# A change to a kernel

A Trainium2 kernel in Tile. Each change is traced through the code before it is run; then its result is given, and at the end why.

## The inputs

From the reference program:

~~~python
D_MODEL = 1024
BATCH = 1
SEQ = 512
DEPTH = 2
CHUNK = 128
N_MIXERS = 2
N_SGU_LAYERS = (DEPTH + 1) // 2
N_RET_LAYERS = DEPTH // 2
EPS = 1e-6
SGU_WIDTH = D_MODEL
SGU_GROUPS = 8
SGU_GROUP_DIM = SGU_WIDTH // SGU_GROUPS
RET_HEADS = 4
RET_QK_DIM = D_MODEL // RET_HEADS
RET_V_DIM = 2 * D_MODEL // RET_HEADS
RET_QK_WIDTH = RET_HEADS * RET_QK_DIM
RET_V_WIDTH = RET_HEADS * RET_V_DIM
RET_IN_WIDTH = 2 * RET_QK_WIDTH + 2 * RET_V_WIDTH
ROPE_BASE = 10000.0
FFN_HIDDEN = -(-8 * D_MODEL // (3 * 256)) * 256
kernel_name = "hybrid_sgu_retention_trunk"
_drawn_inputs = setup_inputs
def setup_inputs(seed: int = 0) -> dict:
    key = jax.random.key(seed)
    ks = jax.random.split(key, 16)
    f32 = jnp.float32
    def nrm(k, shape, scale):
        return jax.random.normal(k, shape, f32) * scale
    na, nb = N_SGU_LAYERS, N_RET_LAYERS
    x = jax.random.normal(ks[0], (BATCH, SEQ, D_MODEL), f32)
    positions = jnp.broadcast_to(jnp.arange(SEQ, dtype=jnp.int32), (BATCH, SEQ))
    return {
        "x": x,
        "positions": positions,
        "mix_norm_g": 1.0 + nrm(ks[1], (DEPTH, D_MODEL), 0.02),
        "ffn_norm_g": 1.0 + nrm(ks[2], (DEPTH, D_MODEL), 0.02),
        "final_norm_g": 1.0 + nrm(ks[3], (D_MODEL,), 0.02),
        "sgu_w_in": nrm(ks[4], (na, D_MODEL, 2 * SGU_WIDTH), D_MODEL ** -0.5),
        "sgu_w_s": nrm(ks[5], (na, SGU_GROUPS, CHUNK, CHUNK), CHUNK ** -0.5),
        "sgu_b_s": 1.0 + nrm(ks[6], (na, SGU_GROUPS, CHUNK), 0.02),
        "sgu_ln_g": 1.0 + nrm(ks[7], (na, SGU_WIDTH), 0.02),
        "sgu_ln_b": nrm(ks[8], (na, SGU_WIDTH), 0.02),
        "sgu_w_out": nrm(ks[9], (na, SGU_WIDTH, D_MODEL), SGU_WIDTH ** -0.5),
        "ret_w_in": nrm(ks[10], (nb, D_MODEL, RET_IN_WIDTH), D_MODEL ** -0.5),
        "ret_gn_g": 1.0 + nrm(ks[11], (nb, RET_V_WIDTH), 0.02),
        "ret_w_out": nrm(ks[12], (nb, RET_V_WIDTH, D_MODEL), RET_V_WIDTH ** -0.5),
        "ffn_w_gu": nrm(ks[13], (DEPTH, D_MODEL, 2 * FFN_HIDDEN), D_MODEL ** -0.5),
        "ffn_w_down": nrm(ks[14], (DEPTH, FFN_HIDDEN, D_MODEL), FFN_HIDDEN ** -0.5),
    }
def setup_inputs(seed=0):
    import zlib
    import numpy as np
    out = dict(_drawn_inputs(seed))
    spreads = {}
    factors = {'ffn_norm_g': 2.939,
     'final_norm_g': 3.003,
     'sgu_b_s': 3.881,
     'sgu_ln_g': 5.808,
     'sgu_ln_b': 6.458,
     'ret_gn_g': 7.015}
    for name, (base, spread) in spreads.items():
        noise = np.random.default_rng([zlib.crc32(name.encode()), seed]).standard_normal(out[name].shape)
        drawn = base * np.exp(spread * noise) if base else spread * noise
        out[name] = __import__('jax').numpy.asarray(drawn.astype(out[name].dtype))
    for name, factor in factors.items():
        out[name] = (out[name] * factor).astype(out[name].dtype)
    return out
~~~

## The kernel

This version passes the check below. Parts that the changes do not touch are left out, as marked.

~~~python
from contextlib import ExitStack
import concourse.bass as bass
import concourse.tile as tile
from concourse import mybir
from concourse.masks import make_identity
from concourse._compat import with_exitstack
F32 = mybir.dt.float32
F32R = mybir.dt.float32r
I32 = mybir.dt.int32
AF = mybir.ActivationFunctionType
ALU = mybir.AluOpType
PSUM = bass.MemoryType.PSUM
P = 128
T = 512
D = 1024
# ... lines 16 to 29 left out
N_GEN = 38
N_TMP = 5
# ... lines 32 to 34 left out
def inv2pi_parts():
    parts, rest, bit = [], INV2PI_EXACT, 14
    for _ in range(5):
        whole = rest >> (EXACT_BITS - bit)
        parts.append(float(whole) * 2.0 ** -bit)
        rest -= whole << (EXACT_BITS - bit)
        bit += 12
    return parts
EXACT_BITS = 96
INV2PI_EXACT = 0x28BE60DB9391054A7F09D5F4
from contextlib import nullcontext
class Job:
    def __init__(self, run, steps=(), work=True):
        self.run, self.steps, self.work = run, list(steps), work
class Chain:
    going = []
    def __init__(self, *steps):
        self.steps = list(steps)
        self.step()
        Chain.going.append(self)
    def step(self):
        if self.steps:
            self.steps.pop(0)()
    def finish(self):
        while self.steps:
            self.step()
    @staticmethod
    def all_step():
        going, Chain.going = Chain.going, []
        for c in going:
            c.step()
        Chain.going = [c for c in going + Chain.going if c.steps]
def pipeline(jobs):
    weighted = [j for j in jobs if j.steps]
    leads = sorted({n for j in weighted for n, _ in j.steps})
    at = dict.fromkeys(leads, 0)
    done = 0
    for job in jobs:
        for n in leads if done else leads[::-1]:
            while at[n] < min(len(weighted), done + n):
                for m, step in weighted[at[n]].steps:
                    if m == n:
                        step()
                at[n] += 1
        if job.steps:
            done += 1
# ... lines 81 to 97 stand in the diff
        return gen.tile(list(shape), dtype, tag="g", name=name)
    def XT(name, shape=(P, KD, T)):
        return xp.tile(list(shape), F32R, tag="x", name=name)
    def TMP(name):
        return tmp.tile([P, T], F32, tag="t", name=name)
    ps_free = [0, 1, 2, 3]
    ps_held = []
    def PS(name, shape=(P, 2, T)):
        s = ps_free.pop(0)
        t = psp.tile(list(shape), F32, tag=f"ps{s}", name=name)
        ps_held.append((t, s))
        return t
    def done(*tiles):
        for t in tiles:
            i = next(i for i, (u, _) in enumerate(ps_held) if u is t)
            ps_free.append(ps_held.pop(i)[1])
    def f32(t):
        return t.bitcast(F32)
    jobs = []
    def then(fn, work=False):
        jobs.append(Job(fn, work=work))
    late = []
    def late_one():
# ... lines 121 to 127 stand in the diff
    nc.gpsimd.memset(eps, EPS)
    onesr = const.tile([P, P], F32R, name="onesr")
    nc.vector.tensor_copy(onesr, ones)
    nc.scalar.activation(const.tile([P, 1], F32, name="first"), ones[:, 0:1], AF.Gelu_apprx_tanh)
    wake = PS("wake")
    for _ in range(WAKE):
        nc.tensor.matmul(wake[:, 0, 0:P], ones, ones, start=True, stop=True)
    done(wake)
    rows_in = {}
    def load_rows(queue, name, *srcs):
        n = sum(w.shape[0] * w.shape[1] for w in srcs) // P
        rows_in[name] = const.tile([n, P], F32, name=f"{name}_rows")
        r = 0
        for w in srcs:
            k = w.shape[0] * w.shape[1] // P
            queue.dma_start(rows_in[name][r:r + k], w.rearrange("l (m p) -> (l m) p", p=P))
            r += k
    def rows_to_cols(name):
        n = rows_in[name].shape[0]
        ps = PS(f"{name}_ps")
        nc.tensor.transpose(ps[:, 0, 0:n], rows_in[name], ident[0:n, 0:n])
        cols = const.tile([P, n], F32, name=f"{name}_cols")
        nc.vector.tensor_copy(cols, ps[:, 0, 0:n])
        done(ps)
        return lambda m: cols[:, m:m + 1]
    def fetch_tile(name, w, k0, nk, slices):
        wr = G(f"wr_{name}")
        c = 0
        for c0, n in slices:
            src = w[k0 * P:(k0 + nk) * P, c0:c0 + n].rearrange("(a p) n -> p a n", p=P)
            nc.sync.dma_start(wr[:, 0:nk, c:c + n], src)
            c += n
        return wr
    def halves(src, name, nk=2, cols=None, shape=(P, 2, T)):
        wh, wl = G(f"wh_{name}", F32R, shape), G(f"wl_{name}", F32R, shape)
        h, l, s = wh[:, 0:nk, :], wl[:, 0:nk, :], src[:, 0:nk, :]
        def high():
            if cols is None:
                nc.scalar.activation(h, s, AF.Copy)
            else:
                for a in range(nk):
                    nc.scalar.activation(h[:, a, :], s[:, a, :], AF.Copy, scale=cols[a])
        def low():
            if cols is None:
# ... lines 172 to 176 left out
    class Weights:
        def __init__(self, name, w, k0, slices, col_of=None):
            self.name, self.w, self.k0, self.slices = name, w, k0, slices
            self.cols = None if col_of is None else [col_of(k0 + a) for a in range(2)]
# ... lines 181 to 192 left out
    X = xpool.tile([P, NC, D], F32, name="X")
    def project_t(name, w, slices, evac, col_of=None, halves=(), mid=None):
        ws = [Weights(f"{name}_{kp}", w, 2 * kp, slices, col_of) for kp in range(KD // 2)]
        ps = []
        def run(kp, t0, t1):
            if not ps:
                ps.extend(PS(f"ps_{name}_{i}") for i in range(2))
            for m in range(4):
                o = ps[m // 2][:, m % 2, t0:t1]
                for a in range(2):
                    k = 2 * kp + a
                    sl = slice(m * P, (m + 1) * P)
                    first = k == 0 and (t1 == T)
                    three(o, ws[kp].h[:, a, sl], ws[kp].l[:, a, sl], xn["h"][:, k, t0:t1], xn["l"][:, k, t0:t1],
                          first, k == KD - 1)
        for kp in range(KD // 2):
            if halves:
                jobs.append(ws[kp].job(lambda kp=kp: run(kp, H, T)))
                if kp in halves:
                    then(late_one)
            else:
                jobs.append(ws[kp].job(lambda kp=kp: run(kp, 0, T)))
            if mid and kp in mid:
                then(mid[kp])
        rest = []
        if halves:
            for kp in range(KD // 2):
                rest.append(Job(lambda kp=kp: run(kp, 0, H)))
                if mid and ("h", kp) in mid:
                    rest.append(Job(mid["h", kp], work=False))
        rest.append(Job(lambda: (evac(ps), done(*ps)), work=False))
# ... lines 224 to 226 left out
    def project_n(name, w, slices, evac, col_of=None):
# ... lines 228 to 234 left out
        for kp in range(KD // 2):
            jobs.append(ws[kp].job(lambda kp=kp: run(kp)))
        then(lambda: (evac(ps), done(*ps)))
# ... lines 238 to 243 left out
    ORDER = ("P1", "P7", "P6", "Q4", "P5", "P2", "P3")
    LATER = ("P1", "P7", "P6", "P2", "P5", "Q4", "P3")
    FIRST = ("P1", "P2", "P7", "P6", "P5", "Q4", "P3")
    SPREAD = ("P1", "P7", "P6", "P2", "Q4", "P5", "P3")
# ... lines 248 to 250 left out
    def seven(name, w, groups, c1, c2, A, evac, mid=None, look=3, turned=False, order=ORDER, dma=(), onto=(),
              tied=(), early=0, apart=False, behind=1, wide=T):
        behind = {"P6": 1 if order is ORDER else 2, "Q4": 2} if wide < T else {"Q4": behind} if "P6" in onto else {}
# ... lines 254 to 256 left out
        asks = [(p, g) for p in order for g in range(len(groups))]
# ... lines 258 to 264 left out
        def load(p, b, g, s, nk):
            raw[p, b, g, s] = G(f"wr_{name}_{p}{b}_{g}_{s}", F32, (P, per, wide))
            nc.sync.dma_start(raw[p, b, g, s][:, 0:nk, :], source(b, g, s, nk))
        def add(p, b, g, s, nk):
            nc.gpsimd.dma_start(raw[p, 0, g, s][:, 0:nk, :], source(b, g, s, nk), accum_op=ALU.add)
        def fetch(p, g, s, nk):
            bs = BLOCKS[p]
            def first():
                load(p, bs[0], g, s, nk)
                raw[p, 0, g, s] = raw[p, bs[0], g, s]
            def second(b):
                return lambda: load(p, b, g, s, nk)
            if p in dma:
                n = len(bs) - 1
                return [(ADD + STEP * (n - 1) + LOAD, first)] + [
                    (ADD + STEP * (n - 1 - i), lambda b=b: add(p, b, g, s, nk)) for i, b in enumerate(bs[1:])]
            if p in FROM:
                return [(FETCH, second("21"))] if p == "Q4" and p not in onto else []
            if p == "P5":
                return [(FETCH, first)]
            return [(FETCH, first)] + [(FETCH, second(b)) for b in bs[1:]]
        def prepare(p, g, s, nk):
            lows = {}
            def plus(a, b):
                a, b = raw[a][:, 0:nk, :], raw[b][:, 0:nk, :]
                nc.vector.tensor_tensor(a, a, b, ALU.add)
            def total():
# ... lines 292 to 295 left out
                elif p == "P5":
                    plus((p, 0, g, s), ("P1", "11", g, s))
                elif p == "P6" and p not in onto:
                    plus((p, 0, g, s), ("P1", "11", g, s))
                elif p == "Q4" and p not in onto:
                    plus((p, 0, g, s), (p, "21", g, s))
            def high():
                parts[p, g, s], high_, lows[0] = halves(raw[p, 0, g, s], f"{name}_{p}_{g}_{s}", nk, shape=(P, per, wide))
                high_()
            def low():
                lows[0]()
                for q in onto:
                    if FROM[q] == p:
                        add(p, BLOCKS[q][-1], g, s, nk)
            return ([] if p in dma else [(SUM, total)]) + [(HIGH, high), (PREP, low)]
# ... lines 311 to 315 left out
        def matmuls(p, g, s, nk, c):
# ... lines 317 to 320 left out
            first = p in opens and (g, s) == steps[0][0:2]
            last = p in closes and (g, s, nk) == steps[-1]
            if not turned:
                for a in range(nk):
                    mm = three(o[:, c, :], ah[:, s + a, cs], al[:, s + a, cs], wh[:, a, :], wl[:, a, :],
                               first and a == 0, last and a == nk - 1)
                return mm
            for m in range(2 * c, min(2 * c + 2, wide // P)):
                ms = slice(m * P, (m + 1) * P)
                for a in range(nk):
                    three(o[:, m, :], wh[:, a, ms], wl[:, a, ms], ah[:, s + a, :], al[:, s + a, :],
                          first and a == 0 and m == 2 * c, last and a == nk - 1)
        def run(i):
            p, (g, s, nk) = order[i // len(steps)], steps[i % len(steps)]
            if apart and p == "P3" and i % len(steps) == 0:
                acc.update({("W", c): PS(f"W{c}_{name}") for c in range(2)})
            elif p in opens and i % len(steps) == 0:
                acc[chain[p]] = PS(f"{chain[p]}_{name}", (P, wide // P, H) if turned else (P, 2, T))
            if s == 0:
                j = asks.index((p, g))
                for q in asks[j:j + (1 if order is FIRST and p in FIRST[:2] or tied and i == 0 else look)]:
                    A(*q, ask=True)
            n = i % len(steps)
            if p != order[-1]:
                for c in range(2):
                    with tc.issue_after(xn["turned"].ins) if (p, n) in tied and c == 0 else nullcontext():
# ... lines 347 to 351 left out
            elif n < len(steps) - by_chunk:
                for c in range(2):
                    matmuls(p, g, s, nk, c)
            elif n == len(steps) - 1:
                for c in range(2):
                    with tc.issue_after(mm.ins) if apart and c == 1 else nullcontext():
# ... lines 358 to 366 left out
        return [Job(lambda i=i: run(i), [(n + early - behind.get(p, 0), step) for n, step in fetch(p, *st_)]
                    + [(n - behind.get(p, 0), step) for n, step in prepare(p, *st_)])
                for i, (p, st_) in enumerate((p, st_) for p in order for st_ in steps)]
    def rows(k0, n):
        return [(list(range(k0, k0 + n // 2)), list(range(k0 + n // 2, k0 + n)))]
    def combos(name, quarter, sizes):
        made = {}
        sums = {}
        def new(n, g, dtype=F32):
            return G(f"{name}_{n}_{g}", dtype, (P, 4, H))[:, 0:sizes[g], :]
        def summed(n, g, a, b, op, dst=None):
            sums[n, g] = new(n, g) if dst is None else sums[dst, g]
            nc.vector.tensor_tensor(sums[n, g], a, b, op)
        def A(p, g, ask=False):
            if (p, g) not in made:
                sign = -1.0 if p in ("P5", "P3") else 1.0
                h, l = new(f"{p}h", g, F32R), new(f"{p}l", g, F32R)
# ... lines 384 to 387 left out
                def total():
                    if p == "P7":
                        summed("S3", g, quarter(g, 0, 0), quarter(g, 1, 0), ALU.subtract)
                    elif p == "P6":
                        summed("S1", g, quarter(g, 1, 0), quarter(g, 1, 1), ALU.subtract)
                        summed("S2", g, sums["S1", g], quarter(g, 0, 0), ALU.subtract)
                    elif p == "P3":
                        summed("S4", g, sums["S2", g], quarter(g, 0, 1), ALU.add, "S2")
                def high():
                    nc.scalar.activation(h, src(), AF.Copy, scale=sign)
# ... lines 398 to 402 left out
                made[p, g] = Chain(*([total] if p in ("P7", "P6", "P3") else []), high, low), (h, l)
            chain, hl = made[p, g]
            if not ask:
                chain.finish()
            return hl
        return A
    def into_x(name, w, groups, A, ready=None, mid=None, look=3, halves=(0, 1), apart=False):
        norm = chunk_norm(name, ready, with_gain if apart else None) if ready else None
# ... lines 411 to 415 left out
        def dma_plus(q, i, j, ps, sign):
            t = G(f"{q}_{name}")
            nc.scalar.activation(t, ps, AF.Copy, scale=sign)
            nc.gpsimd.dma_start(X[:, 2 * i:2 * i + 2, j * T:(j + 1) * T], t, accum_op=ALU.add)
        def evac(p, acc, c):
            if p == "P1" and by_dma:
                dma_plus("s1", 0, 0, acc["X"], 1.0)
            elif p == "P1":
                t, q = G(f"s1_{name}"), X[:, 2 * halves[0]:2 * halves[0] + 2, 0:T]
                Chain(lambda: nc.scalar.activation(t, acc["X"], AF.Copy), lambda: nc.vector.tensor_tensor(q, q, t, ALU.add))
            elif p == "P7" and by_dma:
                dma_plus("s7", 1, 1, acc["Y"], -1.0)
            elif p == "P7":
                plus(1, 1, acc["Y"], ALU.subtract)
            elif p == "P6":
                plus(1, 0, acc["X"], ALU.add)
            elif p in ("Q4", "P5"):
                j, ps, op = (0, acc["Y"], ALU.add) if p == "Q4" else (1, acc["X"], ALU.subtract)
                last = norm and order.index(p) > order.index("P5" if p == "Q4" else "Q4")
# ... lines 435 to 441 left out
            elif p == "P2":
                plus(0, 0, acc["Z"], ALU.add)
# ... lines 444 to 446 left out
            elif norm:
                plus(0, 1, acc["W", c] if apart else acc["X"], ALU.subtract, (c,))
                norm(c, 1)
            elif c == 1:
                plus(0, 1, acc["X"], ALU.subtract)
        mid = dict(mid or {})
        n = sum((len(up) + 1) // 2 for up, low in groups)
        order = SPREAD if apart else ORDER if norm else LATER
        if norm and not apart:
            for at in (("P2", n - 2), ("P2", n - 1)):
                mid[at] = late_one
        if n > 2:
            made = seven(name, w, groups, 0, T, A, evac, mid, look, order=order, dma=("P7",), onto=("P6", "Q4"), apart=apart,
                  behind=1 if apart else 2)
        elif norm:
            made = seven(name, w, groups, 0, T, A, evac, mid, look, order=order, dma=("P7", "P5"), onto=("P6",), early=7)
        else:
            made = seven(name, w, groups, 0, T, A, evac, mid, look, order=order, dma=("P7", "P5"), onto=("Q4",))
        jobs.extend(made)
    def rsqrt_cols(src, n, scale, name):
        def new(q, bufs=2):
            return small.tile([P, n], F32, tag=f"{q}{n}", name=f"{q}_{name}", bufs=bufs)
        a = new("ra")
        nc.vector.tensor_scalar(a, src, scale, EPS, ALU.mult, ALU.add)
# ... lines 471 to 498 left out
    def chunk_norm(name, ready, half=None):
# ... lines 500 to 544 left out
    def normed(name, g, more=None):
        gt = []
        def ready(c, r):
            if not gt:
                gt.append(gain_tile(f"g_{name}", g))
            xs = G(f"xs_{name}_{c}", F32, (P, D))
            nc.vector.scalar_tensor_tensor(xs, X[:, c, :], r, gt[0], ALU.mult, ALU.mult)
            def turn_late():
                with tc.high_priority():
                    ps = turn(c, xs, name, more)
                done(ps)
            late.append(turn_late)
# ... lines 557 to 566 left out
    def xA(name):
# ... lines 568 to 571 left out
        def total(p):
# ... lines 573 to 618 left out
    def finish(c, r):
        for j in range(2):
            js = slice(j * T, (j + 1) * T)
            if (c, j) in gained:
                o = gained[c, j]
                if c == 1:
                    nc.vector.tensor_scalar(o, o, r, None, ALU.mult)
                else:
                    nc.scalar.activation(o, o, AF.Copy, scale=r)
            else:
                o = TMP(f"o{c}_{j}")
                nc.vector.scalar_tensor_tensor(o, X[:, c, js], r, fin[0][:, js], ALU.mult, ALU.mult)
            (nc.scalar if c == 0 else nc.sync).dma_start(out[c * P:(c + 1) * P, js], o)
# ... lines 632 to 680 left out
    def rotary_tables():
# ... lines 682 to 713 left out
        total = G("turns")[:, 0, :]
        nc.vector.scalar_tensor_tensor(total, al, parts[2], low, ALU.mult, ALU.add)
        yield
        for t, part in ((ah, parts[2]), (al, parts[1]), (ah, parts[1]), (al, parts[0]), (ah, parts[0])):
# ... lines 718 to 720 left out
            nc.vector.tensor_tensor(s, total, f, ALU.add)
            frac(s, total)
            yield
        quarter = TMP("quarter")
        nc.vector.tensor_scalar(quarter, total, 0.25, None, ALU.add)
        quarter = frac(quarter, TMP("quarter_turns"))
        nc.scalar.activation(CS[:, 1, :], total, AF.Sin, scale=TWOPI)
# ... lines 728 to 740 left out
    nc.sync.dma_start(add_b, sgu_b_s.rearrange("l g t -> l (g t)").to_broadcast([P, GROUPS * P]))
    R = G("R0")[:, 0, :]
    def prepare_mix():
        ps = PS("wsT", (P, GROUPS, P))
        for g in range(GROUPS):
            nc.tensor.transpose(ps[:, g, :], wsn[:, g, :], ident)
# ... lines 747 to 751 left out
    def prepare_bias():
# ... lines 753 to 755 left out
        for g in range(GROUPS):
            nc.vector.scalar_tensor_tensor(add_b[:, g, :], ps[:, g, :], lnb_col(g), add_b[:, g, :], ALU.mult, ALU.add)
        done(ps)
    def normalize_v():
        mv = small.tile([P, NC, 2], F32, tag="mv", name="mv", bufs=1)
# ... lines 761 to 779 left out
    def gate_u(j, ps):
# ... lines 781 to 790 left out
        if j == 1:
            nc.scalar.activation(small.tile([P, 1], F32, tag="root", name="root"), u[:, 0:1], AF.Square)
            nc.scalar.activation(small.tile([P, 1], F32, tag="root", name="root2"), eps, AF.Sqrt)
    def mix(j, half):
        for i in (2 * half, 2 * half + 1):
# ... lines 796 to 802 left out
            nc.vector.scalar_tensor_tensor(
                mx[g // 2][:, g % 2, :].rearrange("p (c t) -> p c t", t=P), ps[:, i % 2, :].rearrange("p (c t) -> p c t", t=P),
                lng_col(g), add_b[:, None, g, :].to_broadcast([P, NC, P]), ALU.mult, ALU.add)
# ... lines 806 to 813 left out
    def feed_forward(l, ready):
# ... lines 815 to 818 left out
        def hidden(u, i):
            gates[u].finish()
            return hq[u][i]
        def hidden_end(part, i):
            gates[4].finish()
            gates[5].finish()
            return he[part][i][:, 0:3, :]
        xparts = xA(f"f{l}")
        def unit(u, mid=None, order=LATER, tied=()):
            st_ = {}
            n = 2 if u == 5 else 4
            def copy(key, src):
                st_[key] = G(f"{key}_{l}_{u}", F32, (P, 4, H))[:, 0:n, :]
                nc.scalar.activation(st_[key], src, AF.Copy)
            def product(i, r, g, ms):
                if u < 4:
                    parts = [(hq[u][i][:, ms, :], ms)]
                elif u == 4:
# ... lines 837 to 841 left out
            def evac(p, acc, c):
# ... lines 843 to 846 left out
                elif p == "P1":
# ... lines 848 to 850 left out
                elif p == "P6":
                    copy("u2", acc["X"])
                elif p in ("Q4", "P2"):
                    a, ps = (st_["u2"], acc["Y"]) if p == "Q4" else (st_["s1"], acc["Z"])
                    gates[u] = Chain(lambda: nc.vector.tensor_tensor(a, a, ps, ALU.add),
                          lambda: nc.scalar.activation(a, a, AF.Silu),
                          *([lambda: product(0, st_["y7"], a, slice(0, n))] if p == "Q4" else []))
                elif p == "P5":
                    nc.vector.tensor_tensor(st_["y7"], st_["y7"], acc["X"], ALU.add)
                    if u == 5:
                        he.extend([[G(f"he{l}_{a}_{i}", F32, (P, 4, H)) for i in range(2)] for a in range(2)])
                elif p == "P3" and n == 4:
                    product(1, acc["X"], st_["s1"], slice(2 * c, 2 * c + 2))
                elif c == 1:
                    product(1, acc["X"], st_["s1"], slice(0, 2))
            first = order is FIRST
            c1, wide = (u * T, T) if u < 5 else (20 * P, 2 * P)
            return seven(f"gu{l}_{u}", w, rows(0, KD), c1, FF + c1, xparts, evac, mid, turned=True, order=order,
                         dma=("P7", "P5") if u == 0 else ("P7",), onto=("P6", "Q4") if u == 0 else ("Q4",) if u < 5 else (),
                         tied=tied, early=0 if u < 5 else 2, wide=wide)
        t = [list(range(4 * u, 4 * u + 4)) for u in range(5)]
        A = [combos(f"h{l}_0", lambda g, i, j: hidden(j, 1 - i), (4,)),
# ... lines 873 to 875 left out
        one = unit(0, order=FIRST)
        two = unit(1, {("P7", 1): lambda: A[0]("P1", 0, ask=True), ("P5", 0): lambda: A[0]("P7", 0, ask=True), ("P3", 1): lambda: A[0]("P6", 0, ask=True)},
                   order=FIRST, tied=(("P1", 0),))
        opened(one, two, xparts)
        jobs.extend(two[4:])
# ... lines 881 to 885 left out
        into_x(f"dn{l}_1", ffn_w_down[l], [(t[2], t[3]), ([16, 17, 20], [18, 19, 21])], A[1], ready, look=5, apart=ready is finish)
# ... lines 887 to 890 left out
    def rotate(ps, name, dst=None):
        cb = CS[:, 0:1, :].to_broadcast([P, 2, T])
        sb = CS[:, 1:2, :].to_broadcast([P, 2, T])
# ... lines 894 to 896 left out
        def rest():
            nc.vector.tensor_tensor(tc_[:, 0, :], tc_[:, 0, :], ts_[:, 1, :], ALU.subtract)
            nc.vector.tensor_tensor(tc_[:, 1, :], tc_[:, 1, :], ts_[:, 0, :], ALU.add)
        h, l = G(f"{name}h", F32R), G(f"{name}l", F32R)
        return (h, l), (rest, lambda: nc.scalar.activation(h, tc_, AF.Copy),
                        lambda: nc.vector.tensor_tensor(l, tc_, f32(h), ALU.subtract))
    OFF = (0, 512, 0, 896)
    def head(hd):
        st_ = {}
        ready = []
# ... lines 907 to 911 left out
        def project_qk(mid):
# ... lines 913 to 915 left out
            def copy(q, ts, src, sign=1.0):
                if q not in r:
                    r[q] = G(f"r{q}{hd}")
                nc.scalar.activation(r[q][:, :, ts], src, AF.Copy, scale=sign)
            def plus(q, ts, src, op):
                nc.vector.tensor_tensor(r[q][:, :, ts], r[q][:, :, ts], src, op)
            def evac(p, acc, c):
                if p == "P1":
                    copy("q", later, acc["X"])
                elif p == "P7":
                    copy("k", sooner, acc["Y"], -1.0)
                elif p == "P6":
                    copy("q", sooner, acc["X"])
                elif p == "Q4":
                    plus("q", sooner, acc["Y"], ALU.add)
                elif p == "P5":
                    plus("k", sooner, acc["X"], ALU.subtract)
                elif p == "P2":
                    plus("q", later, acc["Z"], ALU.add)
# ... lines 935 to 937 left out
                elif c == 1:
                    copy("k", later, acc["X"], -1.0)
                    st_["qk"].append(rotate(r["k"], f"k{hd}", r["k"]))
            jobs.extend(seven(f"qk{hd}", rw, rows(0, KD), hd * 2 * P, D + hd * 2 * P, xparts, evac, mid, turned=True, order=ORDER,
                              dma=("P7", "P5"), early=2, wide=2 * P))
# ... lines 943 to 945 left out
        def ready_to_score():
            st_["s"] = [(G(f"{n}{hd}", F32R, (P, W2)), const.tile([P, H], F32R, tag=n, name=f"{n}2_{hd}")) for n in ("sh", "sl")]
        def scores(i):
            dec = st_["qk"][0]
            for _, chain in st_["qk"][1:]:
                chain.finish()
# ... lines 952 to 962 left out
            ready.append(Chain(lambda: nc.vector.tensor_tensor(s[:, 0:n], o, dec[:, 0:n], ALU.mult),
                               lambda: nc.scalar.activation(h, s[:, 0:n], AF.Copy),
# ... lines 965 to 967 left out
        def evac(p, acc, c):
            if p == "P1":
                st_["s1"] = G(f"s1_{hd}")
                nc.scalar.activation(st_["s1"], acc["X"], AF.Copy)
            elif p == "P7":
                st_["y7"] = G(f"y7_{hd}")
                nc.scalar.activation(st_["y7"], acc["Y"], AF.Copy)
            elif p == "P6":
                st_["u2"] = G(f"u2_{hd}")
                nc.scalar.activation(st_["u2"], acc["X"], AF.Copy)
            elif p in ("Q4", "P2"):
# ... lines 979 to 981 left out
                ready.append(Chain(lambda: nc.vector.tensor_tensor(r, r, ps, ALU.add),
                                   lambda: nc.scalar.activation(h, r, AF.Copy),
                                   lambda: nc.vector.tensor_tensor(l, r, f32(h), ALU.subtract)))
                st_["v", i] = h, l
            elif p == "P5":
                y, g = st_["y7"], G(f"sg{hd}_0")
                st_["g", 0] = g
                ready.append(Chain(lambda: nc.vector.tensor_tensor(y, y, acc["X"], ALU.add),
# ... lines 990 to 994 left out
        def values():
            for chain in ready:
                chain.finish()
            sh, sl = st_["s"]
            ss = small.tile([P, NC], F32, tag="oss", name=f"oss{hd}")
            o = [None, None]
            for i in (1, 0):
                o = PS(f"pv{hd}_{i}")
                for a in (1, 0):
                    t = 2 * i + a
                    for b in range(t + 1):
                        vh, vl = st_["v", b // 2]
                        c0 = OFF[b] + (t - b) * P
                        h, l = (s_[b == 2][:, c0:c0 + P] for s_ in (sh, sl))
                        three(o[:, a, :], h, l, vh[:, b % 2, :], vl[:, b % 2, :], b == 0, b == t)
                    sq = TMP(f"osq{hd}_{t}")
                    nc.scalar.activation(sq, o[:, a, :], AF.Square, accum_out=ss[:, t:t + 1])
                ro = norm_factor(ss[:, 2 * i:2 * i + 2], T, f"o{hd}_{i}")
                for a in (1, 0):
                    g = st_["g", i][:, a, :]
                    nc.vector.scalar_tensor_tensor(g, o[:, a, :], ro[:, a:a + 1], g, ALU.mult, ALU.mult)
                done(o)
        def turn_z():
            for i in (1, 0):
                zq[hd][i] = G(f"z{hd}_{i}", F32, (P, 4, H))
                ps = PS(f"zT{hd}_{i}", (P, 4, H))
                for m in range(4):
                    for a in range(2):
                        nc.tensor.transpose(ps[:, m, a * P:(a + 1) * P], st_["g", i][:, a, m * P:(m + 1) * P], ident)
                for m in range(4):
                    nc.scalar.activation(zq[hd][i][:, m, :], ps[:, m, :], AF.Copy, scale=gn_col(4 * hd + m))
                done(ps)
        def first(mid):
            return project_t(f"qk{hd}", rw, ((hd * 256, 256), (D + hd * 256, 256)), after_qk, halves=(0, 2), mid=mid)
        def second(mid=None, between=()):
            made = seven(f"vg{hd}", rw, rows(0, KD), 2 * D + hd * T, 4 * D + hd * T, xparts, evac,
                  {("P7", 0) if hd == 0 else ("P1", 1): lambda: rotated(0), ("P7", 1): lambda: rotated(1),
                   ("P2", 1): lambda: (ready_to_score(), scores(0), scores(1)),
                   ("P5", 1): lambda: (scores(2), scores(3)), **(mid or {})}, order=LATER, dma=("P7", "P5"), onto=("P6", "Q4") if between else ("Q4",),
                  tied=(("P1", 1),) if between else ())
            jobs.append(made[0])
            if between:
                then(late_one)
            jobs.append(made[1])
            jobs.extend(between)
            jobs.extend(made[2:])
            if hd < 3:
                then(values)
        return first, project_qk, second, turn_z, values
    outA = combos("z", lambda g, i, j: zq[2 * g + j][i], (4, 4))
    heads = [head(hd) for hd in range(HEADS)]
    for hd, (first, project_qk, second, turn_z, values) in enumerate(heads):
        rest = ()
        if hd == 0:
            rest = first({("h", 0): lambda: xparts("P7", ask=True), ("h", 1): lambda: xparts("P5", ask=True), ("h", 2): lambda: xparts("P6", ask=True),
                   ("h", 3): lambda: xparts("P3", ask=True)})
        else:
            project_qk({("P6", 0): heads[hd - 1][3]})
        second({("P6", 1): lambda: outA("P1", 0, ask=True), ("Q4", 0): lambda: outA("P7", 0, ask=True), ("Q4", 1): lambda: outA("P6", 0, ask=True)} if hd == 3 else None, rest)
    t = [list(range(4 * hd, 4 * hd + 4)) for hd in range(HEADS)]
    into_x("ro", ret_w_out[0], [(t[0], t[1]), (t[2], t[3])], outA, normed("f1", ffn_g[1:2], raw_copy("f1")),
# ... lines 1056 to 1061 stand in the diff
    import numpy as np
    half = 128
    invf = (1.0 / (10000.0 ** (np.arange(half) / half))).astype(np.float32).reshape(half, 1)
    log_gamma = np.log1p(-(2.0 ** (-5.0 - np.arange(HEADS)))).astype(np.float32).astype(np.float64)
    diff = (np.arange(T)[None, :] - np.arange(P)[:, None]).astype(np.float64)
    table = np.where(diff >= 0, np.exp(log_gamma[:, None, None] * np.maximum(diff, 0.0)), 0.0) / 16.0
    return {"invf": invf, "decay": table.astype(np.float32)}
def kernel(**inputs):
    import numpy as np
    import concourse.bacc as bacc
    from concourse.bass_utils import run_bass_kernel_spmd
    nc = bacc.Bacc("TRN2", target_bir_lowering=False, num_devices=1, dynamic_dma_scratch_size=2048)
    arrays = {n: np.ascontiguousarray(inputs[n]) for n in _INS}
    arrays["x"] = arrays["x"].reshape(T, D)
    arrays |= _constants()
    arrays = {f"in_{n}": a for n, a in arrays.items()}
    args = [nc.dram_tensor(n, a.shape, mybir.dt.from_np(a.dtype), kind="ExternalInput").ap() for n, a in arrays.items()]
    args.append(nc.dram_tensor("out_0", (T, D), F32, kind="ExternalOutput").ap())
    with tile.TileContext(nc, schedule_with_timeline_sim=True) as tc:
        trunk(tc, *args)
    r = run_bass_kernel_spmd(nc, [arrays], core_ids=[0])
    return np.asarray(r.results[0]["out_0"]).reshape(1, T, D)
~~~

## The check

Each version is built for the chip and then run in the instruction-level simulator with its race detector on. The run must end, and the outputs must be finite and agree with the reference within bounds. A version can fail by a data race, a semaphore race, a deadlock, NaN or inf, wrong values, a read of memory that it has not written, or a refusal by the build. The simulator fills memory that was never written with NaN and refuses most reads of bytes that still belong to an earlier tile. Tile gives a tile its slot at its first write; tiles of one tag take their slots in the order in which the code first writes them, while other ready work may be reordered; a deadlock over slots is found when the kernel is built. The race detector takes semaphore waits and drains, with what follows from them, as order. Queue order serves between TensorE's matmuls and transposes, except in the row-tile case below; on another engine it does not order a compute instruction's write after an earlier compute instruction's read, whatever the distance. It also counts as data races, when nothing orders them, two engines on one PSUM bank and 32-partition quadrant, reads included; two matmuls from different row tiles of one tiling mode into one bank and quadrant; and two Pool instructions in which different Q7 cores both read or both write the same 16 partitions, the cores being counted from each operand's start partition. A wait on an engine's compute instruction covers its earlier compute instructions. Most reads of SBUF or PSUM bytes last written under another tensor's name are refused, padding included.

## Change 1, to the kernel above

~~~diff
--- before.py
+++ after.py
@@ -81,17 +81,344 @@
         if job.work:
             Chain.all_step()
         job.run()
+ENGINE_OF = {"tensor": "PE", "vector": "DVE", "scalar": "ACT", "gpsimd": "POOL", "sync": "SP"}
+BANK = 512
+RESULT = 35
+TO_PE = 55
+HW_DMAS = 8
+class Virtual:
+    def __init__(self, rec, pool, shape, dtype, tag, name, bufs, psum):
+        import numpy as np
+        self.rec, self.pool, self.dims, self.dtype, self.tag, self.name, self.bufs = rec, pool, list(shape), dtype, tag, name, bufs
+        free = 1
+        for n in self.dims[1:]:
+            free *= n
+        self.grain = BANK if psum else max(1, free // 64)
+        self.index = np.broadcast_to(np.arange(free).reshape([1] + self.dims[1:]), self.dims)
+        self.users, self.left, self.real, self.history, self.granted = [], 0, None, [], None
+        self.first = None
+    def view(self):
+        return View(self, self.index, ())
+    def __getitem__(self, key):
+        return self.view()[key]
+    def __getattr__(self, name):
+        if name.startswith("_"):
+            raise AttributeError(name)
+        return getattr(View(self, self.index, ()), name)
+    def realize(self):
+        if self.real is None:
+            extra = {} if self.bufs is None else {"bufs": self.bufs}
+            if self.tag is not None:
+                extra["tag"] = self.tag
+            self.real = self.pool.real.tile(self.dims, self.dtype, name=self.name, **extra)
+        return self.real
+class View:
+    def __init__(self, tile, index, path):
+        self.tile, self.index, self.path = tile, index, path
+    @property
+    def shape(self):
+        return list(self.index.shape)
+    def __getitem__(self, key):
+        return View(self.tile, self.index[key], self.path + (("item", key),))
+    def rearrange(self, *a, **k):
+        return View(self.tile, self.index, self.path + (("rearrange", a, k),))
+    def bitcast(self, *a):
+        return View(self.tile, self.index, self.path + (("bitcast", a, {}),))
+    def to_broadcast(self, *a):
+        return View(self.tile, self.index, self.path + (("to_broadcast", a, {}),))
+    def realize(self):
+        t = self.tile.realize()
+        for step in self.path:
+            t = t[step[1]] if step[0] == "item" else getattr(t, step[0])(*step[1], **step[2])
+        return t
+    def mask(self):
+        import numpy as np
+        m = 0
+        for i in np.unique(self.index[0].ravel() // self.tile.grain):
+            m |= 1 << int(i)
+        return m
+    def width(self):
+        n = 1
+        for k in self.index.shape[1:]:
+            n *= k
+        return n
+class Pool:
+    def __init__(self, rec, real, bufs, psum):
+        self.rec, self.real, self.bufs, self.psum = rec, real, bufs, psum
+    def tile(self, shape, dtype, tag=None, name=None, bufs=None):
+        return Virtual(self.rec, self, shape, dtype, tag, name, bufs, self.psum)
+class Op:
+    __slots__ = ("n", "engine", "call", "before", "after", "tiles", "new", "busy", "took", "table", "kind", "start", "end",
+                 "late", "left", "ready", "ins", "what", "slow", "then")
+class Recorder:
+    def __init__(self, tc):
+        self.tc, self.real = tc, tc.nc
+        self.ops, self.held = [], {}
+        for attr in ENGINE_OF:
+            setattr(self, attr, EngineProxy(self, attr))
+    def pool(self, real, bufs, psum=False):
+        return Pool(self, real, bufs, psum)
+    def add(self, engine, call, reads, writes, what, busy, took, table=None, kind=None, slow=0):
+        op = Op()
+        op.n, op.engine, op.call, op.what, op.busy, op.took, op.table, op.kind = len(self.ops), engine, call, what, busy, took, table, kind
+        op.before, op.after, op.then, op.tiles, op.new, op.ins, op.slow = set(), [], [], [], [], None, slow
+        seen = set()
+        for views, w in ((reads, False), (writes, True)):
+            for v in views:
+                t, m = v.tile, v.mask()
+                for q, qm, qw in t.history:
+                    if q is not op and (w or qw) and qm & m:
+                        op.before.add(q)
+                if id(t) not in seen:
+                    seen.add(id(t))
+                    op.tiles.append(t)
+                    t.users.append(op)
+                    if t.first is None:
+                        t.first = op
+                        op.new.append(t)
+                        if t.pool.psum:
+                            was = self.held.get(t.tag)
+                            self.held[t.tag] = t
+                            op.before.update(was.users if was else ())
+        for views, w in ((reads, False), (writes, True)):
+            for v in views:
+                t, m = v.tile, v.mask()
+                if w:
+                    t.history = [h for h in t.history if h[1] & ~m]
+                t.history.append((op, m, w))
+        for q in op.before:
+            (q.then if q.engine == engine == "PE" else q.after).append(op)
+        self.ops.append(op)
+        return op
+    def issue_after(self, ins):
+        return nullcontext()
+    def high_priority(self):
+        return nullcontext()
+class EngineProxy:
+    def __init__(self, rec, attr):
+        self.rec, self.attr, self.real = rec, attr, getattr(rec.real, attr)
+    def __getattr__(self, name):
+        real = getattr(self.real, name)
+        if not callable(real):
+            return real
+        def call(*args, **kwargs):
+            return self.rec.record(self.attr, name, args, kwargs)
+        return call
+def as_view(a):
+    return a.view() if isinstance(a, Virtual) else a
+def real_of(a):
+    return a.realize() if isinstance(a, (Virtual, View)) else a
+def record(self, attr, name, args, kwargs):
+    args = [as_view(a) for a in args]
+    kwargs = {k: as_view(a) for k, a in kwargs.items()}
+    writes, reads = [], []
+    if "out" in kwargs:
+        writes.append(kwargs["out"])
+    elif args:
+        writes.append(args[0])
+    if "accum_out" in kwargs:
+        writes.append(kwargs["accum_out"])
+    if "accum_op" in kwargs:
+        reads.append(args[0])
+    reads += [a for a in args[1:] if isinstance(a, View)]
+    reads += [a for k, a in kwargs.items() if isinstance(a, View) and k not in ("out", "accum_out")]
+    writes = [w for w in writes if isinstance(w, View)]
+    engine = ENGINE_OF[attr]
+    table = kind = None
+    slow = 0
+    n = writes[0].width() if writes else reads[0].width()
+    psum = any(r.tile.pool.psum for r in reads)
+    if name == "dma_start":
+        kind = "add" if "accum_op" in kwargs else "load" if writes else "store"
+        size = n * 4 * (writes or reads)[0].shape[0]
+        busy = {"SP": 450, "POOL": 1200, "ACT": 100}[engine]
+        took = busy
+        slow = max(60, size * (2 if kind == "add" else 1) * 1350 // 524288)
+    elif name == "transpose":
+        busy, took = 109, 275
+    elif engine == "PE":
+        n = args[2].width()
+        busy = 4 * n // 2.4 if args[2].tile.dtype == F32 else max(60, n / 2.4 + 13.5)
+        busy = int(busy)
+        took = busy + 166
+    elif engine == "DVE":
+        inputs = [r for r in reads if r.width() > 1 or n == 1]
+        two = name in ("tensor_tensor", "scalar_tensor_tensor", "bn_stats") or psum
+        busy = int(66 + (1.042 if two else 0.524) * (reads[0].width() if name == "bn_stats" else n))
+        if name == "scalar_tensor_tensor" and isinstance(args[2], View):
+            busy += 60
+        took = busy + 84
+    elif engine == "ACT":
+        func = args[2]
+        busy = int(90 + 0.835 * n) + (95 if "accum_out" in kwargs else 0)
+        took = busy + 120 + (95 if "accum_out" in kwargs else 0)
+        table = None if func in (AF.Copy, AF.Square) else str(func)
+    else:
+        busy = took = int(100 + 1.4 * n)
+    fn = getattr(getattr(self.real, attr), name)
+    def call():
+        return fn(*[real_of(a) for a in args], **{k: real_of(a) for k, a in kwargs.items()})
+    what = f"{name} {(writes or reads)[0].tile.name}"
+    return self.add(engine, call, reads, writes, what, busy, took, table, kind, slow)
+Recorder.record = record
+LAND = 2200
+MARGIN = 600
+TABLE = 1290
+def order_of(rec, report=None):
+    import heapq
+    ops = rec.ops
+    at = 0
+    for op in ops:
+        op.late = None
+        if op.engine == "PE":
+            op.late = at
+            at += op.busy
+    total = at
+    def gap(op, q):
+        return TO_PE if q.engine == "PE" else RESULT
+    def issue_to_landing(op):
+        return op.busy + LAND + op.slow + MARGIN
+    lazy = {}
+    for op in reversed(ops):
+        by = min([lazy[q] - gap(op, q) for q in op.after], default=total)
+        if op.engine == "PE":
+            lazy[op] = op.late
+        else:
+            lazy[op] = by - (issue_to_landing(op) if op.kind else op.took)
+    free = {}
+    for op in sorted(ops, key=lambda o: (-lazy[o], -o.n)):
+        if op.engine == "PE":
+            continue
+        by = min([q.late - gap(op, q) for q in op.after], default=total)
+        if op.kind:
+            ended = min(by - MARGIN, free.get("dma", total))
+            free["dma"] = ended - op.slow
+            by = ended - op.slow - LAND
+            op.late = min(by, free.get(op.engine, by)) - op.busy
+        else:
+            op.late = min(by - op.took, free.get(op.engine, by) - op.busy)
+        free[op.engine] = op.late
+    classes = {}
+    for op in ops:
+        for t in op.new:
+            if t.tag is not None:
+                classes.setdefault((id(t.pool), t.tag), []).append(t)
+    waiting, slots, of_tile = {}, {}, {}
+    for key, tiles in classes.items():
+        tiles.sort(key=lambda t: (t.first.late, t.first.n))
+        waiting[key], slots[key] = tiles[::-1], tiles[0].bufs or tiles[0].pool.bufs
+        for t in tiles:
+            of_tile[id(t)] = key
+            t.granted = None
+    for op in ops:
+        op.left, op.ready, op.start, op.end = len(op.before), 0, None, None
+        for t in op.tiles:
+            t.left = len(t.users)
+    now = 0
+    events = []
+    busy_until = dict.fromkeys(ENGINE_OF.values(), 0)
+    queue = {e: [] for e in busy_until}
+    dma_free = 0
+    flying = {"hw": [], "sw": []}
+    table = None
+    ends = {}
+    serial = 0
+    def post(time, what):
+        nonlocal serial
+        serial += 1
+        heapq.heappush(events, (time, serial, what))
+    def grant():
+        for key, tiles in waiting.items():
+            while tiles and slots[key]:
+                slots[key] -= 1
+                tiles.pop().granted = now
+    for op in ops:
+        if not op.left:
+            queue[op.engine].append(op)
+    grant()
+    finished = 0
+    def can(op):
+        return op.left == 0 and op.ready <= now and all(t.tag is None or t.granted is not None for t in op.new)
+    def finish(op):
+        nonlocal finished
+        finished += 1
+        for q in op.after:
+            q.left -= 1
+            q.ready = max(q.ready, now + gap(op, q))
+            if q.left == 0:
+                queue[q.engine].append(q)
+                post(q.ready, None)
+        for t in op.tiles:
+            t.left -= 1
+            if t.left == 0 and t.tag is not None:
+                slots[of_tile[id(t)]] += 1
+        grant()
+    post(0, None)
+    while events:
+        now, _, what = heapq.heappop(events)
+        if what is not None:
+            finish(what)
+        if events and events[0][0] == now:
+            continue
+        for e in queue:
+            while busy_until[e] <= now:
+                op = None
+                if e == "PE":
+                    op = min((o for o in queue[e] if can(o)), key=lambda o: o.n, default=None)
+                else:
+                    for o in queue[e]:
+                        if can(o):
+                            if o.kind:
+                                fly = flying["sw" if e == "POOL" else "hw"]
+                                if len(fly) >= HW_DMAS and fly[-HW_DMAS] > now:
+                                    continue
+                            cost = o.late + (3 * TABLE if o.table and o.table != table else 0)
+                            if op is None or (cost, o.n) < best:
+                                op, best = o, (cost, o.n)
+                if op is None:
+                    break
+                queue[e].remove(op)
+                for q in op.then:
+                    q.left -= 1
+                    if q.left == 0:
+                        queue["PE"].append(q)
+                op.start = now
+                held = op.busy
+                if op.table and op.table != table:
+                    table = op.table
+                    held += TABLE
+                busy_until[e] = now + held
+                post(busy_until[e], None)
+                if op.kind:
+                    begin = max(now + op.busy + LAND - 300, dma_free)
+                    dma_free = begin + op.slow
+                    op.end = dma_free + 300
+                    fly = flying["sw" if e == "POOL" else "hw"]
+                    fly.append(op.end)
+                    post(op.end, None)
+                else:
+                    op.end = now + held - op.busy + op.took
+                post(op.end, op)
+    if finished < len(ops):
+        stuck = [o for o in ops if o.start is None]
+        raise RuntimeError(f"no order: {len(stuck)} left at {now}, first {[(o.what, o.engine, o.left) for o in stuck[:8]]} "
+                           f"{ {k[1]: (slots[k], len(w)) for k, w in waiting.items() if w} }")
+    if report is not None:
+        report(ops, total, now)
+    return sorted(ops, key=lambda o: (o.start, o.n))
+def emit(rec):
+    with rec.tc.manual_schedule():
+        for op in order_of(rec):
+            op.call()
 @with_exitstack
 def trunk(ctx, tc, x, positions, mix_g, ffn_g, fin_g, sgu_w_in, sgu_w_s, sgu_b_s, sgu_ln_g, sgu_ln_b,
           sgu_w_out, ret_w_in, ret_gn_g, ret_w_out, ffn_w_gu, ffn_w_down, invf, decay, out):
-    nc = tc.nc
-    const = ctx.enter_context(tc.tile_pool(name="const", bufs=1))
-    xpool = ctx.enter_context(tc.tile_pool(name="xpool", bufs=1))
-    gen = ctx.enter_context(tc.tile_pool(name="gen", bufs=N_GEN))
-    xp = ctx.enter_context(tc.tile_pool(name="xp", bufs=2))
-    tmp = ctx.enter_context(tc.tile_pool(name="tmp", bufs=N_TMP))
-    small = ctx.enter_context(tc.tile_pool(name="small", bufs=2))
-    psp = ctx.enter_context(tc.tile_pool(name="psp", bufs=1, space=PSUM))
+    rec = Recorder(tc)
+    nc, tc = rec, rec
+    def pool(name, bufs, **space):
+        return rec.pool(ctx.enter_context(rec.tc.tile_pool(name=name, bufs=bufs, **space)), bufs, bool(space))
+    const, xpool, gen, xp = pool("const", 1), pool("xpool", 1), pool("gen", N_GEN), pool("xp", 2)
+    tmp, small, psp = pool("tmp", N_TMP), pool("small", 2), pool("psp", 1, space=PSUM)
     W2 = 2 * T
     H = T // 2
     def G(name, dtype=F32, shape=(P, 2, T)):
@@ -121,7 +448,7 @@
         if late:
             late.pop(0)()
     ident = const.tile([P, P], F32, name="ident")
-    make_identity(nc, ident)
+    rec.add("POOL", lambda: make_identity(rec.real, ident.realize()), [], [ident.view()], "identity", 600, 600)
     ones = const.tile([P, P], F32, name="ones")
     nc.gpsimd.memset(ones, 1.0)
     eps = const.tile([P, 1], F32, name="eps")
@@ -1056,6 +1383,7 @@
            {("P1", 1): heads[3][4], ("P7", 1): heads[3][3]})
     feed_forward(1, finish)
     pipeline(jobs)
+    emit(rec)
 _INS = ["x", "positions", "mix_norm_g", "ffn_norm_g", "final_norm_g", "sgu_w_in", "sgu_w_s", "sgu_b_s", "sgu_ln_g",
         "sgu_ln_b", "sgu_w_out", "ret_w_in", "ret_gn_g", "ret_w_out", "ffn_w_gu", "ffn_w_down"]
 def _constants():
~~~

### Trace

1. The hunks.
- Hunk 1 adds `Virtual`, `View`, `Pool`, `Recorder`, `record`, `order_of` and `emit`. `nc` and `tc` become `rec`. All seven pools (`const`, `xpool`, `gen` 38, `xp` 2, `tmp` 5, `small` 2, `psp` 1 with tags `ps0` to `ps3`) are wrapped. Instructions are recorded, reordered, then issued inside `manual_schedule()`.
- Hunk 2 records `make_identity` as one POOL op that writes `ident`.
- Hunk 3 adds `emit(rec)` after `pipeline(jobs)`.

2. Do the proxies carry the printed calls? `View` forwards `shape`, indexing, `rearrange`, `bitcast` and `to_broadcast`. `ident[0:n, 0:n]` gives `index[0]` of n entries. `add_b[:, None, g, :]` is valid numpy indexing. `record` reads `args[2]` for matmul (`ones`, a View), for activation (`AF.Copy`) and for `scalar_tensor_tensor`; these are positional in the printed calls. `xn["turned"].ins` and `mm.ins` resolve, because `Op.__slots__` has `ins` and `add` sets it to None. `realize` passes `name=self.name`, so an untagged tile takes its own name. The bodies of `three`, `rsqrt_cols` and `chunk_norm` are left out.

3. Are the masks wide enough? The index is not updated after `rearrange` or `to_broadcast`, so `mask()` covers the source slice. For `mx[g // 2][:, g % 2, :].rearrange(...)` that is the same 512 elements. The printed `bitcast` is F32R to F32, the same element size. `mask` ignores partitions, which only adds edges. Small tiles: `ss` [128, 4] has grain `max(1, 4 // 64)` = 1, one bit per column.

4. Does pruning lose an edge? `t.history = [h for h in t.history if h[1] & ~m]` drops an entry whose grains are all covered by the new write. The new write already has that entry in `before` (`(w or qw) and qm & m`). A later reader of the same grain depends on the new write and so follows the dropped op transitively. Case: `G` tile [128, 2, 512], grain 1024 // 64 = 16. A write to columns 0:8 and a write to 8:16 share bit 0, so the second follows the first, and a reader follows both. Closed by the `before.add` loop running ahead of the pruning.

5. In-place and accumulating ops. `tensor_tensor(a, a, b, ...)` lists `a` in writes and in reads. `dma_start(..., accum_op=ALU.add)` has `args[0]` in writes and appends it to reads, so `add(p, b, ...)` follows `load` and any reader of `raw[p, 0, g, s]`. `accum_out=ss[:, t:t + 1]` is a write. The DRAM stores to `out` have `writes` filtered empty; in `finish` they cover `out[c*128:(c+1)*128, js]`, disjoint for each (c, j).

6. PSUM accumulation order. Grain is 512 fp32, one bank. Two matmuls into one bank share a bit, so they get an edge through `q.then`. Take the turned case, `acc` shape [128, 4, 256]: m = 0, 1 lie in bank 0 and m = 2, 3 in bank 1. The flag is `first and a == 0 and m == 2 * c`, so only m = 0 and m = 2 clear bits. The Trainium skill, "PSUM — Partial Sum Buffer", states that `first_mm` clears the whole bank's bits, so m = 1 must come after m = 0. The shared bit gives that edge. In `project_t` with halves, `run(kp, H, T)` for kp = 0 opens the bank with `t1 == T`, and `run(kp, 0, H)` writes columns 0:256 of the same bank later. The edge again holds.

7. Does the sort keep that edge? `sorted(ops, key=(o.start, o.n))`. A `then` successor joins the PE queue when its predecessor starts, and `busy_until["PE"]` is at least 60 later, so its start is larger. An `after` successor starts at `now + 35` or `now + 55` past the predecessor's end. Emission therefore respects every recorded edge, and Tile derives its dependencies from that emitted order.

8. PE order across banks can differ from `n`, since PE takes the smallest ready `n`. Different banks hold independent groups. The Trainium skill, "TensorE: Matmul & The Clock Gate", states that matmuls start and end in program order, so the emitted order is the write order. `rows_to_cols` transposes with n partitions into its own PS tile, so no second row tile shares its bank.

9. Two readers of one bank on different engines: `history` adds no edge between two reads. In `values`, ACT squares `o[:, a, :]`, and DVE reads it later through `ro`, which depends on `ss`. Tile serializes same-bank pairs of two engines within one tensor, and that covers the remaining cases. How `manual_schedule` treats this tracking is not printed.

10. PSUM slot reuse. Four tags of 2 banks fill 8 banks. `op.before.update(was.users)` ties the first op on a new `ps{s}` tile to all users recorded so far on the previous one. Can a user be recorded later? In `into_x.evac`, `Chain(lambda: activation(t, acc["X"], ...), ...)` runs its first step in the constructor, so the PSUM read is recorded at once, and the deferred step touches `q` and `t` only. `gates[u]` and the `ready` chains also read `ps` in their first step. A late user would still count in `t.left = len(t.users)`, and the slot returns only at `t.left == 0`. First ops are PE, whose `late` rises with `n`, so the grant order matches the record order.

11. SBUF slots. Tiles are granted in `first.late` order, and a granted tile holds a slot until its last user finishes. For `tmp`: 5 grants at time 0, the sixth after one tile's last user ends. A first write starts only after its grant, so in emission order at most `bufs` tiles of a tag are live at each first write. Tile takes a slot from the free pool at the first write, and the release depends only on earlier-emitted ops, so the emitted order has no slot cycle. Untagged tiles skip the count; `const` names are distinct in the printed lines.

12. Can `order_of` stall and raise "no order"? That needs the granted tiles to wait on an ungranted one. For an `after` edge, `op.late <= q.late - gap - took`, so a producer's tile sorts ahead of its consumer's. A stall needs more tiles of one tag alive in `late` order than the tag has slots, for example more than 38 for `gen` or more than 1 for `sh`/`sl` in `const`. For `sh`, head hd + 1's tile is first written after its own qk projection, which is later in PE time than `values` of head hd. The `gen` peak cannot be counted from the printed lines.

13. Dropped hints. `issue_after` and `high_priority` become `nullcontext()`. They added NoSync order or priority, not data waits. The `root2` activation and `first` only warm tables, and nothing reads what the `root` one writes. `make_identity` and the memsets write separate tiles on Pool; Tile places their waits.

14. Weighing. No printed line shows a lost dependency, a broken accumulation group or new space. The possible faults, in order: a stall in `order_of` or a proxy gap in omitted code (build refusal), then a slot deadlock under `manual_schedule`. The riskiest new access is the first matmul into a reused `ps{s}` tile, closed by `op.before.update(was.users ...)` and the grant test in `can`. The version is expected to pass.

Verdict before the run: it passes the check (chance of passing: 66 in 100).

### Result

The version deadlocked.

~~~text
DeadlockException: Deadlock detected!
Tile wh_gu0_1_Q4_0_2_1977 (needed by I-1978, InstActivation from kernel.py::260) is waiting for a slot of tag 'g' of pool 'gen' (bufs=38); all of that tag's slots are held by s1_0_0_1467, s1_0_1_1753, u2_0_0_1835, wh_gu0_0_P3_0_0_1708, wh_gu0_0_P3_0_2_1729, wh_gu0_1_P5_0_0_1869, wh_gu0_1_P5_0_2_1918, wh_gu0_1_P6_0_0_1846, wh_gu0_1_P6_0_2_1857, wh_gu0_1_P7_0_0_1787, wh_gu0_1_P7_0_2_1797, wh_gu0_1_Q4_0_0_1947, wl_gu0_0_P3_0_0_1731, wl_gu0_0_P3_0_2_1745, wl_gu0_1_P5_0_0_1892, wl_gu0_1_P5_0_2_1932, wl_gu0_1_P6_0_0_1866, wl_gu0_1_P6_0_2_1879, wl_gu0_1_P7_0_0_1802, wl_gu0_1_P7_0_2_1817, wl_gu0_1_Q4_ [cut]
If the tiles on a line above must be live at the same time, raise bufs= for their tag or give some of them another tag.
  line 1408, in kernel: with tile.TileContext(nc, schedule_with_timeline_sim=True) as tc:
~~~

## Trying a fix

The message says that the first write of `wh_gu0_1_Q4_0_2`, by I-1978, finds all 38 slots of `g` taken; the holder list is cut. The emitted order therefore keeps more tiles live than `order_of` counted. `add` puts a tile in `op.new` only for its first recorded user, and `can` tests grants only for `op.new`. A later write to other grains of the tile has no edge to that first one. In `halves` with `cols`, `high` writes `h[:, a, :]` for each a apart; with a = 0 refused for want of a grant, a = 1 may start, taking an uncounted slot. Matmuls into the second bank of an ungranted `ps{s}` tile slip through likewise, past `was.users`. The write that overran here is likely of this kind. The grant must gate every user; `can` covers both pools.

~~~diff
--- before.py
+++ after.py
@@ -339,5 +339,5 @@
     finished = 0
     def can(op):
-        return op.left == 0 and op.ready <= now and all(t.tag is None or t.granted is not None for t in op.new)
+        return op.left == 0 and op.ready <= now and all(t.tag is None or t.granted is not None for t in op.tiles)
     def finish(op):
         nonlocal finished
~~~

With every user gated, no recorded instruction touches a tagged tile before its grant, so the emitted order keeps at most 38 `g` tiles, and one tile per `ps{s}`, between first and last user. The risk is that uncounted slots had hidden a shortage: `order_of` may now end in its "no order" error, since grants go by `first.late` alone. How the manual schedule frees slots is not printed either. These weigh about as much as the cure. Chance of passing: 50 in 100.

The patched version passed the check.

The run confirms that testing grants over `op.tiles` is enough: the patch cures the fault for the check, and the feared "no order" error did not come. The patched version was not run on a chip. Which write overran stays unproven. The patch gives up starts made before a tile's grant; the reordering stays. `was.users` still serves only the first op, but the grant test now covers the other bank.

## Why change 1 failed

The rule comes from the check and the code: Tile gives a tile its slot at its first emitted write, while `order_of` counts it from its grant. Tile's count is sure to stay within that of `order_of` only if no op on the tile can start before the grant, whichever op was recorded first. Before the change no second slot count existed: Tile scheduled the instructions itself and took the slots at the writes it met.

On a chip. The build stops while the instructions are being ordered, so no program exists and nothing reaches a chip.

The trace in hindsight. Step 11 went wrong: "A first write starts only after its grant, so in emission order at most `bufs` tiles of a tag are live". It took the first recorded op for the first emitted write. Step 4 tested two writes that share a grain, and no step asked which of two writes that share none takes the slot. The slice loop of `fetch_tile` and `h[:, a, :]` in `halves` are printed cases of separate writes into one tile.

Steps 10 and 14 carry the same gap: they close PSUM reuse with an edge and a grant test that only the first op on a `ps{s}` tile had. Step 14 listed a slot deadlock, but tied it to `manual_schedule` rather than to `can`. The stall in `order_of`, which it put in its first group of possible faults, did not occur in either version. Step 12 also claimed too much: `order_of` sets a PE op's `late` to its running total (`op.late = at`), so `op.late <= q.late - gap - took` need not hold where the producer is on PE. The patched version passed with the grants still sorted by `first.late`.

To carry over. When a change reorders recorded instructions under its own slot count, check that every instruction touching a tile waits for the grant, by its own test or through an edge from an instruction that does, and not only the first one recorded. Test it on a tile whose disjoint parts are written by instructions with no edge between them.
